# A change to a kernel

A Trainium2 kernel in raw Bass. Each change is traced through the code before it is run; then its result is given, and at the end why.

## The inputs

From the reference program:

~~~python
D_MODEL = 1024
BATCH = 1
SEQ = 1024
DEPTH = 1
A_W = D_MODEL // 2
CONV_A = 31
B_W = D_MODEL // 2
CONV_B = 3
C_HEADS = 8
C_HEAD_DIM = 64
C_W = C_HEADS * C_HEAD_DIM
Q_BLOCK = 128
M_HEADS = 4
M_HEAD_DIM = 64
M_W = M_HEADS * M_HEAD_DIM
MEM_LEN = 256
N_BRANCH = 4
ALPHA = (2.0 * DEPTH) ** 0.25
BETA = (8.0 * DEPTH) ** -0.25
LN_EPS = 1e-5
SPLITS = (
    2 * A_W, A_W,
    B_W, B_W, B_W, B_W,
    C_W, C_W, C_W, C_HEADS, C_W,
    M_W, M_W,
    N_BRANCH * D_MODEL,
)
IN_COLS = sum(SPLITS)
SPLIT_CUTS = tuple(int(c) for c in np.cumsum(SPLITS)[:-1])
kernel_name = 'hybrid_gated_conformer_shortconv_fox_memxattn'
_drawn_inputs = setup_inputs
def setup_inputs(seed: int = 0) -> dict:
    key = jax.random.key(seed)
    ks = jax.random.split(key, 20)
    f32 = jnp.float32
    nrm = lambda k, shape, scale: jax.random.normal(k, shape, f32) * scale
    return {
        'x': nrm(ks[0], (BATCH, SEQ, D_MODEL), 1.0),
        'mem': nrm(ks[1], (BATCH, MEM_LEN, D_MODEL), 1.0),
        'w_in': nrm(ks[2], (DEPTH, D_MODEL, IN_COLS), D_MODEL ** -0.5),
        'b_forget': jax.random.uniform(ks[3], (DEPTH, C_HEADS), f32, 1.0, 5.0),
        'conv_a_w': nrm(ks[4], (DEPTH, CONV_A, A_W), CONV_A ** -0.5),
        'conv_a_b': nrm(ks[5], (DEPTH, A_W), 0.02),
        'ln_a_g': 1.0 + nrm(ks[6], (DEPTH, A_W), 0.05),
        'ln_a_b': nrm(ks[7], (DEPTH, A_W), 0.02),
        'conv_b_w': nrm(ks[8], (DEPTH, CONV_B, B_W), CONV_B ** -0.5),
        'w_kv_mem': nrm(ks[9], (DEPTH, D_MODEL, 2 * M_W), D_MODEL ** -0.5),
        'mem_ln_g': 1.0 + nrm(ks[10], (D_MODEL,), 0.05),
        'mem_ln_b': nrm(ks[11], (D_MODEL,), 0.02),
        'p_a': nrm(ks[12], (DEPTH, A_W, D_MODEL), BETA * A_W ** -0.5),
        'p_b': nrm(ks[13], (DEPTH, B_W, D_MODEL), BETA * B_W ** -0.5),
        'p_c': nrm(ks[14], (DEPTH, C_W, D_MODEL), BETA * C_W ** -0.5),
        'p_m': nrm(ks[15], (DEPTH, M_W, D_MODEL), BETA * M_W ** -0.5),
        'w_out': nrm(ks[16], (DEPTH, D_MODEL, D_MODEL), BETA * D_MODEL ** -0.5),
        'ln_g': 1.0 + nrm(ks[17], (DEPTH, D_MODEL), 0.05),
        'ln_b': nrm(ks[18], (DEPTH, D_MODEL), 0.02),
    }
def setup_inputs(seed=0):
    import zlib
    import numpy as np
    out = dict(_drawn_inputs(seed))
    spreads = {}
    factors = {'mem': 5.878,
     'b_forget': 188.16,
     'conv_a_b': 64.0,
     'ln_a_g': 200.0,
     'ln_a_b': 200.0,
     'w_kv_mem': 5.636,
     'mem_ln_g': 8.0,
     'mem_ln_b': 22.44,
     'p_m': 5.514,
     'ln_b': 2.909,
     'conv_a_w': 2.865,
     'conv_b_w': 8.0,
     'p_b': 8.0,
     'p_c': 64.0}
    for name, (base, spread) in spreads.items():
        noise = np.random.default_rng([zlib.crc32(name.encode()), seed]).standard_normal(out[name].shape)
        drawn = base * np.exp(spread * noise) if base else spread * noise
        out[name] = __import__('jax').numpy.asarray(drawn.astype(out[name].dtype))
    for name, factor in factors.items():
        out[name] = (out[name] * factor).astype(out[name].dtype)
    return out
~~~

## The kernel

This version passes the check below. Parts that the changes do not touch are left out, as marked.

~~~python
from contextlib import ExitStack
import concourse.bass as bass
from concourse import mybir
F32 = mybir.dt.float32
F32R = mybir.dt.float32r
ACT = mybir.ActivationFunctionType
ALU = mybir.AluOpType
AX = mybir.AxisListType
P = 128
BIG = 1.0e30
def hybrid_mixer(nc, xT, x, mem, w_in, b_forget, conv_a_wT, conv_a_b, ln_a_g, ln_a_b, conv_b_wT,
                 w_kv_mem, mem_ln_g, mem_ln_b, p_a, p_b, p_c, p_m, w_out, ln_g, ln_b, out):
    D, T = xT.shape
    KT = D // P
    HALF = T // 2
    NT = T // P
    DT = D // P
# ... lines 18 to 25 left out
    M_W = w_kv_mem.shape[1] // 2
    M_HEADS = M_W // DH
    CT = A_W // P
    MP = M_W // P
# ... lines 30 to 32 left out
    assert A_W == B_W == C_W == CT * P and A_W & (A_W - 1) == 0 and CT == 4 and NT == 8 and MT == 2 and MP == 2
    assert KT == 8 and DT == 8
# ... lines 35 to 41 left out
    PAIRS = ([("a_v", 0), ("a_u", 0), ("a_v", 1), ("a_u", 1)]
             + [(name, i) for i in range(2) for name in ("b_c", "b_h", "b_gate", "b_b")]
             + [("g", i) for i in range(4 * DT // 2)] + [("a_gate", 0), ("a_gate", 1)])
# ... lines 45 to 64 left out
    S_M = S_C + 4 * CT
    S_P = S_M + 1
    BR_A, BR_B, BR_C, BR_M = 0, 1, 2, 3
    P_TILES = ([(BR_A, dt) for dt in range(DT)] + [(BR_B, dt) for dt in range(DT)] + [(BR_C, 0), (BR_C, 1)]
               + [(BR_M, dt) for dt in range(DT)] + [(BR_C, dt) for dt in range(2, DT)])
    S_END = S_P + len(P_TILES)
    TILE = {S_P + n: bd for n, bd in enumerate(P_TILES)}
    S_OF = {bd: s for s, bd in TILE.items()}
    IN_M = 2 * DT
    def p_k(s):
        return MP if TILE[s][0] == BR_M else CT
    OU = NT // 2
    OSEQ = [(u, p) for u in range(OU) for p in ORDER]
    NOQ = len(OSEQ)
    OSLOT = {up: j for j, up in enumerate(OSEQ)}
    O_RING = 5
    OUT_B = {1: 0, 5: 1, 6: 2, 2: 3, 7: 4, 3: 5, 4: 6}
    LAST_C = S_END - 2
    def half_no(s, h):
# ... lines 84 to 97 stand in the diff
    BASE = (nc.sbuf_base + 63) // 64 * 64
    KB = 1024
    def at_(name, shape, dt, off):
        return nc.alloc_sbuf_tensor_at(name, shape, dt, offset=BASE + off)
    KH = KT // 2
    xT_hi = at_("xT_hi", [P, 2, KT, HALF], F32R, 0)
    xT_lo = at_("xT_lo", [P, 2, KT, HALF], F32R, 32 * KB)
# ... lines 105 to 169 left out
    zm_raw = at_("zm_raw", [P, MP, T], F32, 104 * KB)
    zm_lo = at_("zm_lo", [P, MP, T], F32R, 104 * KB)
    zm_hi = at_("zm_hi", [P, MP, T], F32R, 144 * KB)
# ... lines 173 to 178 left out
    merged = at_("merged", [P, DT, T], F32, 32 * KB)
    gate_home = {s: (196, 200)[s % 2] for s in TILE}
    for dt in range(2, 6):
        gate_home[S_OF[BR_M, dt]] = 4 * dt - 8
    GATE_NO, loads = {}, {}
    for s in TILE:
# ... lines 185 to 235 left out
    g_dram = nc.dram_tensor("gate_scratch", [4 * DT, P, T], F32, kind="Internal").ap()
# ... lines 237 to 239 left out
    with ctx:
# ... lines 241 to 243 left out
        def bank(n):
            return pj[:, n, :] if n < 4 else pt[:, n - 4, :] if n < 6 else po[:, n - 6, :]
        def pt_bank(x):
            return (pt[:, 0, :], pt[:, 1, :], po[:, 1, :])[x % 3]
        def bank_x(u):
            return bank(3 * (u % 2))
        def bank_y(u):
            return bank(3 * (u % 2) + 1)
        def bank_z(u):
            return bank(3 * (u % 2) + 2)
# ... lines 254 to 312 left out
        s_add = sem("branch_added")
        s_addm = sem("memory_branch_added")
# ... lines 315 to 325 left out
        s_pjfree = sem("half_evacuated")
# ... lines 327 to 357 left out
        s_tlo = sem("pT_lo_made")
        s_pv = sem("pv_accumulated")
        s_osh = sem("o_half_shifted")
        s_oadd = sem("o_halves_added")
        s_zpre = sem("z_product_made")
        s_wor = sem("out_rows_loaded")
        s_ot = sem("out_block_sum_made")
# ... lines 365 to 368 left out
        s_obl = sem("out_block_lo_made")
# ... lines 370 to 391 left out
        UNITS = 2 * NT
# ... lines 393 to 397 left out
        TB_PAIR = 2 + 2 * TB_HEAD
# ... lines 399 to 402 left out
        PV_PAIR = 2 * (NT // 2)
        assert TB_PAIR % 2 == 0
        M_FILL = [(S_M, h, k, KT) for h in range(2) for k in range(KT)]
        M_FILL += [(s, h, k, CT) for s in range(S_P, S_P + IN_M) for h in range(2) for k in range(CT)]
# ... lines 407 to 419 left out
        def added(s):
            return (s_add, ADD_NO[s]) if s in ADD_NO else (s_addm, ADDM_NO[s])
# ... lines 422 to 427 left out
        def z_tiles(br):
            if br == BR_A:
                return [t[:, :] for t in za_hi], [t[:, :] for t in za_lo], 0
            if br == BR_B:
                return [zb_hi[:, k, :] for k in range(CT)], [zb_lo[:, k, :] for k in range(CT)], CT
            if br == BR_C:
                return [z_hi[:, k, :] for k in range(CT)], [z_lo[:, k, :] for k in range(CT)], 2 * CT
            return [zm_hi[:, k, :] for k in range(MP)], [zm_lo[:, k, :] for k in range(MP)], 3 * CT
# ... lines 436 to 442 left out
        def _(sp):
# ... lines 444 to 481 left out
            def store_z(u, home, z0, count):
                for n in range(2):
                    sp.wait_ge(s_zs, count + n + 1)
                    sp.dma_start(z_dram[z0 + n, :, :], slot[home][:, n, :]).then_inc(s_zst, 16)
            for u in range(NP - 2):
                load_pair(u + 2)
                name, i = PAIRS[u]
                if name == "b_b":
                    store_z(u, 3, CT + 2 * i, 2 * i)
                if name == "g":
# ... lines 492 to 509 stand in the diff
                if u == AG0 - 2:
                    sp.wait_ge(s_conv, CONV_OPS * CT)
                    sp.dma_start(wf_raw[:, :, :], w_in[:, col["f"]:col["f"] + HEADS].rearrange("(k p) c -> p k c", p=P)
                                 ).then_inc(s_wf, 16)
                    for t, src in ((memg[:, :], mem_ln_g), (memb[:, :], mem_ln_b),
                                   (bf[:, :], b_forget.rearrange("(h o) -> h o", o=1))):
                        sp.dma_start(t, src).then_inc(s_par, 16)
# ... lines 517 to 559 left out
            def load_p(s):
                br, dt = TILE[s]
                w = (p_a, p_b, p_c, p_m)[br]
                load_w(s, s % 2, w[:, dt * P:(dt + 1) * P].rearrange("(k p) c -> p k c", p=P), p_k(s))
            def load_gate(s):
                br, dt = TILE[s]
                home = gate_home[s]
                if home in (196, 200):
                    if s == S_P:
                        sp.wait_ge(s_pjfree, 2 * S_M)
                    elif s == S_P + 1:
                        sp.wait_ge(s_zpre, CT)
                    elif s == S_OF[BR_M, 6] or s == S_OF[BR_M, 7]:
                        sp.wait_ge(*added(S_OF[BR_M, (s - S_P) % 2]))
                    elif TILE[s - 2][0] == BR_A:
                        sp.wait_ge(s_pjfree, 2 * (s - 2) + 2)
                    else:
                        sp.wait_ge(*added(s - 2))
                    sp.dma_start(gate_at[home][:, :], g_dram[br * DT + dt, :, :]).then_inc(s_gl0[s % 2], 16)
                else:
                    sp.wait_ge(s_pj, 2 * S_OF[BR_B, DT - 1] + 2)
                    sp.dma_start(gate_at[home][:, :], g_dram[br * DT + dt, :, :]).then_inc(s_glx[home], 16)
            def load_out_block(n):
                if n in (0, 3, 5):
                    kh, nh = {0: (0, 0), 3: (1, 0), 5: (1, 1)}[n]
                    src = w_out[kh * HALF:(kh + 1) * HALF, nh * HALF:(nh + 1) * HALF].rearrange("(k p) n -> p k n", p=P)
                else:
                    src = t_dram[:, :, {1: 0, 4: 1, 6: 2, 2: 3}[n], :].rearrange("k p n -> p k n")
                sp.dma_start(ob_raw[n][:, :, :], src).then_inc(s_wo[n], 16)
            for i in range(2):
                sp.wait_ge(s_gst[i], 16 * len(GATE_PAIRS) // 2)
            for s in range(S_P, S_END + 2):
                if s < S_END:
                    load_p(s)
                if s - 2 >= S_P:
                    load_gate(s - 2)
                if s == S_P + 5:
# ... lines 597 to 620 stand in the diff
            for t in range(2):
                sp.dma_start(x_tok[:, t, :], x[t * P:(t + 1) * P, :]).then_inc(s_xtk[t], 16)
            sp.dma_start(lng_b[:, :], ln_g.partition_broadcast(P)).then_inc(s_lnp, 16)
            sp.dma_start(lnb_b[:, :], ln_b.partition_broadcast(P)).then_inc(s_lnp, 16)
            def store_tile(t):
                sp.wait_ge(s_yo, t + 1)
                sp.dma_start(out[t * P:(t + 1) * P, :], y_tok[:, t % 2, :]).then_inc(s_store[t % 2], 16)
# ... lines 628 to 641 left out
            if e < RING:
                return ring_hi[:, e, :, :], ring_lo[:, e, :, :]
            return first_hi[e - RING][:, :, :], first_lo[e - RING][:, :, :]
        def first_src(e):
            return w_pair[e // 2 % 2][:, KH:KT, e % 2 * P:(e % 2 + 1) * P]
        def first_rows(n):
            u, k = n % 2, n // 2
# ... lines 649 to 655 stand in the diff
            if p == 5:
                return o_s1[:, :, :]
            k0, n = {1: (0, 0), 6: (0, 0), 2: (KH, 0), 3: (KH, 0), 7: (0, 1), 4: (KH, 1)}[p]
            return merged[:, k0:k0 + KH, (2 * u + n) * P:(2 * u + n + 1) * P]
        O_SUM_NO = {(u, n): 4 * u + i + 1 for u in range(OU) for i, n in enumerate((1, 3, 2, 4))}
        def merged_sum(eng, ops, u, n):
            a11, a12, a21, a22, s1 = (out_src(u, p) for p in (1, 2, 7, 4, 5))
# ... lines 663 to 668 left out
            elif n == 3:
                eng.wait_ge(s_osum, O_SUM_NO[u, 1])
                dst, in0, in1, op = a21, a11, a21, ALU.subtract
            elif n == 2:
# ... lines 673 to 681 left out
        def _(pe):
# ... lines 683 to 689 left out
            def product(j):
                u, p = SEQ[j]
                if p == 1:
                    if u >= 4:
                        pe.wait_ge(s_xfree[u % 2], u // 2 - 1)
                    elif u == 2:
# ... lines 696 to 699 left out
                elif p == 2:
# ... lines 701 to 705 left out
                elif p == 5:
                    if u >= 4:
                        pe.wait_ge(s_sum, SUM_NO[u - 2, 3])
                    elif u == 2:
# ... lines 710 to 713 left out
                elif p == 6:
                    pe.wait_ge(s_copy, COPY_NO[u, 1])
                    dst = bank_x(u)
                elif p == 7:
                    pe.wait_ge(s_copy, COPY_NO[u, 6])
                    dst = bank_x(u)
                elif p == 3:
# ... lines 721 to 743 left out
            for _ in range(12):
                nc.tensor.matmul(bank(7), warm[:, 0:P], warm[:, :], start=True, stop=True)
            for k in range(KH):
                for part in range(3):
                    for g in range(4):
# ... lines 749 to 753 left out
                        nc.tensor.matmul(bank(g), w[:, g, k, :], x[:, 0, k, :], start=part == 0 and k == 0, stop=False)
            def first_half(g, q):
                h, e = g // 4, g % 4 + 4 * q
                w_h, w_l = first_w(e)
                for w, x, part in ((w_h, xT_hi, 0), (w_h, xT_lo, 1), (w_l, xT_hi, 2)):
                    for k in range(KH):
# ... lines 760 to 765 left out
                        mm = nc.tensor.matmul(bank(g), w[:, k, :], x[:, h, KH * q + k, :],
# ... lines 767 to 787 left out
            def k_steps(s, j, h, k0, k1, bank, nk=KT):
                for k in range(k0, k1):
# ... lines 790 to 793 left out
                    nc.tensor.matmul(pj[:, bank, :], w_hi[:, j % 2, k, :], hi, start=k == 0, stop=False)
                    nc.tensor.matmul(pj[:, bank, :], w_hi[:, j % 2, k, :], lo, start=False, stop=False)
                    mm = nc.tensor.matmul(pj[:, bank, :], w_lo[:, j % 2, k, :], hi, start=False, stop=k == nk - 1)
                if k1 == nk:
                    mm.then_inc(s_pj, 1)
            def p_steps(s, h, k0, k1, b):
                br, dt = TILE[s]
                hi, lo, z0 = z_tiles(br)
                nk = p_k(s)
                for k in range(k0, k1):
                    for e, piece in enumerate(pieces(nk)):
                        if h == 0 and k == piece.start:
                            pe.wait_ge(s_wlo, 2 * s + 1 + e)
                    if h == 0 and dt == 0:
                        pe.wait_ge(s_zl, z0 + k + 1)
                    nc.tensor.matmul(bank(b), w_hi[:, s % 2, k, :], hi[k][:, hs(h)], start=k == 0, stop=False)
                    nc.tensor.matmul(bank(b), w_hi[:, s % 2, k, :], lo[k][:, hs(h)], start=False, stop=False)
                    mm = nc.tensor.matmul(bank(b), w_lo[:, s % 2, k, :], hi[k][:, hs(h)], start=False,
                                          stop=k == nk - 1)
                if k1 == nk:
                    mm.then_inc(s_pj, 1)
            def stream_tile(s, j, back=3, halves=range(2)):
                for h in halves:
                    if back == 3:
                        pe.wait_ge(s_pjfree, 2 * s + h - 3)
                    elif back == 0 and h == 0:
                        pe.wait_ge(s_pjfree, 2 * s)
                    k_steps(s, j, h, 0, KT, 2 * (j % 2) + h)
            def stream_part(s, j, n0, n1):
                for n in range(n0, n1):
                    d, h, k = n // (2 * KT), n // KT % 2, n % KT
                    if k == 0:
                        pe.wait_ge(s_pjfree, 2 * (s + d) + h - 1)
                    k_steps(s + d, j + d, h, k, k + 1, h)
            def m_fill(n0, n1):
                for s, h, k, nk in M_FILL[n0:n1]:
                    if k == 0 and s == S_M:
                        pe.wait_ge(s_pjfree, 2 * s + h - 1)
                    elif k == 0 and s == S_M + 1 and h == 0:
                        pe.wait_ge(s_tlo, TB_PAIR * CT)
                    elif k == 0:
                        pe.wait_ge(s_pjfree, 2 * s + h - 2)
                    if s == S_M:
                        k_steps(s, s, h, k, k + 1, h)
                    else:
                        p_steps(s, h, k, k + 1, m_bank(s, h))
# ... lines 840 to 867 left out
            def turn(c, u):
# ... lines 869 to 871 left out
                for n, slots in enumerate(batches(i)):
                    x_ = TB_PAIR * c + tb_before(u) + n
                    if x_ >= 3:
                        pe.wait_ge(s_tlo, x_ - 2)
# ... lines 876 to 880 left out
            def weigh(c, n):
                a, top = n // (NT // 2), 2 * (n % (NT // 2)) + 1
                u = 2 * n + 1
                pe.wait_ge(s_tlo, TB_PAIR * c + tb_before(u) + len(batches(u % NT)))
                if c or n:
                    pe.wait_ge(s_oadd, PV_PAIR * c + n)
# ... lines 887 to 893 left out
            def turn_v(c):
                pe.wait_ge(s_pjfree, 8 * c + 4 if c else 6)
                for b in range(2):
                    if c:
                        pe.wait_ge(s_tlo, TB_PAIR * c + b - 1)
# ... lines 899 to 938 left out
            for c in range(MP):
# ... lines 940 to 960 left out
            pe.wait_ge(s_pjfree, 2)
# ... lines 962 to 965 left out
            pe.wait_ge(s_kvl, 2 * MP + MT)
            for c in range(CT):
                pair(c, c == CT - 1)
            TB, PV, UN = TB_PAIR * CT, PV_PAIR * CT, UNITS * CT
# ... lines 970 to 981 left out
            def mweigh(g):
                pe.wait_ge(s_tlo, TB + 2 * g + 2)
                pe.wait_ge(s_oadd, PV + 2 * g)
# ... lines 985 to 996 left out
            for w in range(2 * NT):
                m_fill(PER * w, PER * w + 5)
                pe.wait_ge(s_pn, UN // 2 + w + 1)
                pe.wait_ge(s_tlo, TB + w - 1)
# ... lines 1001 to 1005 left out
                if w % 2 == 0 and w:
                    mweigh(w // 2 - 1)
                if w + 2 < 2 * NT:
                    mscores(w + 2)
            for s in range(S_P + IN_M, LAST_C):
                for h in range(2):
                    if s == S_P + IN_M:
# ... lines 1013 to 1038 stand in the diff
                elif p == 2:
                    if u == 3:
                        pe.wait_ge(s_yk, 3)
                elif p == 7:
                    pe.wait_ge(s_ocp, 3 * u + 3)
                elif p == 3:
                    pe.wait_ge(s_ocp, 3 * u + 2)
                else:
# ... lines 1047 to 1053 stand in the diff
                    hi, lo = ob_hi[OUT_B[p]][:, k, :], ob_lo[OUT_B[p]][:, k, :]
                    nc.tensor.matmul(dst, w_h, hi, start=k == 0 and p in (1, 2, 5), stop=False, skip_group_check=True)
                    nc.tensor.matmul(dst, w_h, lo, start=False, stop=False, skip_group_check=True)
                    mm = nc.tensor.matmul(dst, w_l, hi, start=False, stop=k == KH - 1, skip_group_check=True)
                mm.then_inc(s_out_pj, 1)
            for j in range(NOQ):
                out_product(j)
# ... lines 1061 to 1070 left out
        def _(act):
# ... lines 1072 to 1155 left out
            def first_tanh(g):
                act.wait_ge(s_grp, g + 1)
                nc.scalar.activation(slot[0][:, g % 2, g // 4 * HALF:(g // 4 + 1) * HALF], bank(g), ACT.Tanh,
# ... lines 1159 to 1245 left out
            def evac_half(s, bank, h, func, scale, dst=xt):
                act.wait_ge(s_pj, 2 * s + h + 1)
                if h == 0:
                    act.wait_ge(s_pjfree, 2 * s)
                nc.scalar.activation(dst[:, h * HALF:(h + 1) * HALF], pj[:, bank, :], func, scale=scale).then_inc(s_xt, 1)
# ... lines 1251 to 1281 left out
            for c in range(MP):
# ... lines 1283 to 1289 left out
            for m in range(MT):
                act.wait_ge(s_kv, MP + m + 1)
                nc.scalar.activation(vm_stack[:, m, :, 0, :],
                                     pt[:, m, 0:M_W].rearrange("p (h d) -> p h d", d=DH), ACT.Copy).then_inc(s_kvh, 1)
            def raw_half(s, h, dst, scale):
                act.wait_ge(s_pj, 2 * s + h + 1)
                nc.scalar.activation(dst[:, h * HALF:(h + 1) * HALF], pj[:, h, :], ACT.Copy,
                                     scale=scale).then_inc(s_pjfree, 1)
            def out_shift(a, n, count, first=False):
                b, o = DH * a, DH * (1 - a)
                act.wait_ge(s_pv, count + 1)
                if not first:
                    act.wait_ge(s_oadd, count)
# ... lines 1303 to 1327 left out
            def pair(c, last):
                s = 4 * c
                for k in range(UNITS):
# ... lines 1331 to 1347 left out
                    for a, kq, kk in ((0, 9, 10), (1, 14, 15)):
                        if k == kq:
                            act.wait_ge(s_s, UNITS * c + NT * (a + 1))
                            act.wait_ge(s_pjfree, 8 * c + 8)
                            q_hi(a, q_raw, q_stack)
                        if k == kk and not last:
                            act.wait_ge(s_pjfree, 8 * c + 10)
# ... lines 1355 to 1373 left out
            act.wait_ge(s_pjfree, 2)
            q_hi(0, q_raw, q_stack)
            act.wait_ge(s_pjfree, 4)
# ... lines 1377 to 1384 left out
            TB, PV, UN = TB_PAIR * CT, PV_PAIR * CT, UNITS * CT
            def mexp(w):
                act.wait_ge(s_sp, UN + w + 1)
                if w >= 2:
                    act.wait_ge(s_tb, TB + w - 1)
# ... lines 1390 to 1394 left out
            def mturned_hi(w):
                act.wait_ge(s_tb, TB + w + 1)
                if w % 2 == 0:
                    act.wait_ge(s_pv, PV + w)
# ... lines 1399 to 1401 left out
            out_shift(1, UNITS // 2 - 1, PV - 1)
            act.wait_ge(s_zld, 16 * CT)
            act.wait_ge(s_pv, PV)
            def m_shift(g):
                act.wait_ge(s_pv, PV + 2 * g + 2)
                act.wait_ge(s_oadd, PV + 2 * g)
# ... lines 1408 to 1415 left out
            for w in range(2 * NT):
# ... lines 1417 to 1422 left out
                for s in M_SPLITS.get(w, ()):
                    split_w(s // 2, s % 2, p_k(s))
# ... lines 1425 to 1438 left out
                if w in (11, 12):
                    if w == 11:
                        act.wait_ge(s_zpre, CT)
                        act.wait_ge(s_pj, 2 * S_OF[BR_A, DT - 1] + 2)
                    for k in (2 * w - 22, 2 * w - 21):
                        nc.scalar.activation(z_hi[:, k, :], z_raw[:, k, :], ACT.Copy).then_inc(s_zh, 1)
                if w == 13:
                    act.wait_ge(s_zpre, CT + 1)
                    nc.scalar.activation(zm_hi[:, 0, :], zm_raw[:, 0, :], ACT.Copy).then_inc(s_zh, 1)
            mturned_hi(2 * NT - 1)
            m_shift(NT - 1)
            act.wait_ge(s_zpre, CT + MP)
            nc.scalar.activation(zm_hi[:, 1, :], zm_raw[:, 1, :], ACT.Copy).then_inc(s_zh, 1)
            def out_block_hi(n):
# ... lines 1453 to 1469 stand in the diff
                    nc.scalar.activation(block_bank(n, k), ob_raw[n][:, k, :], ACT.Copy, scale=0.5).then_inc(s_obc, 1)
            def out_ring_hi(j):
                u, p = OSEQ[j]
                if j >= O_RING:
                    act.wait_ge(s_out_pj, j - O_RING + 1)
                elif j == 3:
                    act.wait_ge(s_pj, 2 * S_END)
                if p in SUM_IN:
                    act.wait_ge(s_osum, O_SUM_NO[u, SUM_IN[p]])
                elif j == 0:
                    act.wait_ge(s_add, ADD_NO[S_OF[BR_C, 3]])
                    act.wait_ge(s_wlo, 2 * S_END)
# ... lines 1482 to 1485 left out
                act.wait_ge(s_out_pj, OSLOT[u, p] + 1)
                if u:
                    act.wait_ge(s_pre, 3 * (u - 1) + {1: 1, 5: 2, 6: 3}[p])
                nc.scalar.activation(o_cp[p][:, :], out_bank(u, p), ACT.Copy).then_inc(s_ocp, 1)
            def out_std(t):
                act.wait_ge(s_mvr, t + 1)
                nc.scalar.activation(rstd[:, t % 2:t % 2 + 1], mv[:, t % 2, 1:2], ACT.Sqrt,
# ... lines 1493 to 1506 stand in the diff
                        out_copy(u, p)
                    if u and p == 5:
# ... lines 1509 to 1517 stand in the diff
        @block.gpsimd
        def _(pool):
            def lo_make(j):
                u, p = SEQ[j]
                pool.wait_ge(s_rhi, j + 1)
                nc.gpsimd.tensor_tensor(ring_lo[:, j % RING, :, :], w_src(u, p), ring_hi[:, j % RING, :, :],
                                        ALU.subtract).then_inc(s_rlo, 1)
            def s_make(u, n):
# ... lines 1526 to 1533 left out
                elif n == 3:
                    pool.wait_ge(s_sadd, S_NO[u, 1])
                    dst, in0, in1, op = a21, a11, a21, ALU.subtract
                elif n == 2:
# ... lines 1538 to 1625 left out
            def z_product(c):
                pool.wait_ge(s_oadd, PV_PAIR * (c + 1))
                pool.wait_ge(s_pjfree, 8 * c + 14)
                nc.gpsimd.tensor_tensor(z_raw[:, c, :], z_raw[:, c, :], sg[:, :], ALU.mult).then_inc(s_zpre, 1)
            normalise(0, 0)
            normalise(0, 1)
            for c in range(CT):
                pair(c, c == CT - 1)
            z_product(CT - 1)
            def add_back(s):
                br, dt = TILE[s]
# ... lines 1637 to 1644 stand in the diff
                if s < S_END:
                    split_w(s, s, p_k(s))
                if s - 2 in ADD_NO:
                    add_back(s - 2)
            def out_lo(j):
                pool.wait_ge(s_orh, j + 1)
                nc.gpsimd.tensor_tensor(o_ring_lo[j % O_RING][:, :, :], out_src(*OSEQ[j]), o_ring_hi[j % O_RING][:, :, :],
# ... lines 1652 to 1663 left out
        def _(dve):
# ... lines 1665 to 1672 left out
            def result(u, p):
# ... lines 1674 to 1691 left out
                elif p == 7:
# ... lines 1693 to 1701 left out
            def glu_part(u, part):
# ... lines 1703 to 1709 left out
                elif part == 1:
# ... lines 1711 to 1718 left out
            def block_sum(k, n):
                b11, b12, b21, b22 = (ob_rows[k % 2][:, q // 2, q % 2 * HALF:(q % 2 + 1) * HALF] for q in range(4))
                if n == 0:
                    dve.wait_ge(s_wor, 64 * (k // 2 + 1))
                else:
                    dve.wait_ge(s_ot, 4 * k + n)
                dst, in0, in1 = ((b11, b12, b11), (b12, b22, b12), (b22, b22, b11), (b21, b21, b22))[n]
                nc.vector.tensor_tensor(dst, in0, in1, ALU.subtract).then_inc(s_ot, 1)
            def conv_op(ct, k):
# ... lines 1728 to 1732 left out
                elif k < CONV_OPS - 2:
# ... lines 1734 to 1738 left out
            def silu_gate(u, part):
# ... lines 1740 to 1746 left out
                elif part == 1:
# ... lines 1748 to 1786 left out
            def first_glu(g):
# ... lines 1788 to 1790 left out
                nc.vector.scalar_tensor_tensor(out=glu[:, g % 2, PAD_A + h * HALF:PAD_A + (h + 1) * HALF],
                                               in0=slot[0][:, g % 2, h * HALF:(h + 1) * HALF], scalar=1.0, in1=bank(g),
# ... lines 1793 to 1803 left out
            for u in range(2, NP):
                name, pair_i = PAIRS[u]
                before = PAIRS[u - 1][0]
                for i, p in enumerate(ORDER):
# ... lines 1808 to 1852 left out
                                                       ).then_inc(s_zs, 1)
                    if name == "b_b" and p == 4:
                        dve.wait_ge(s_prod, j + 1)
                        nc.vector.tensor_tensor(slot[3][:, 1, 0:HALF], bank_x(u), slot[1][:, 1, 0:HALF],
                                                ALU.mult).then_inc(s_xfree[1], 1)
                        dve.wait_ge(s_xfree[1], u // 2)
                        dve.wait_ge(s_xfree[0], u // 2)
# ... lines 1860 to 1868 stand in the diff
                            conv_op(n // CONV_OPS, n % CONV_OPS)
                    if (u, i) in ((16, 0), (20, 0), (AG0 - 4, 0)):
                        ct = (u - 12) // 4
                        dve.wait_ge(s_conv, CONV_OPS * (ct + 1))
                        dve.wait_ge(s_ots, 16 * KH)
                        if ct > 1:
                            dve.wait_ge(s_lsum, ct - 1)
# ... lines 1876 to 1928 left out
            def raw_evac(s, j, dst, scale=None):
                for h in range(2):
                    dve.wait_ge(s_pj, 2 * s + h + 1)
                    if scale is None:
                        nc.vector.tensor_copy(dst[:, hs(h)], pj[:, 2 * (j % 2) + h, :]).then_inc(s_pjfree, 1)
                    else:
                        nc.vector.tensor_scalar(dst[:, hs(h)], pj[:, 2 * (j % 2) + h, :], scale, None,
                                                ALU.mult).then_inc(s_pjfree, 1)
# ... lines 1937 to 1993 left out
            def out_add(a, n, dst, count):
                b = DH * a
                dve.wait_ge(s_osh, count + 1)
                nc.vector.tensor_tensor(dst[b:b + DH], po[b:b + DH, 0, 0:2 * P], otmp[b:b + DH, :],
                                        ALU.add).then_inc(s_oadd, 1)
            def gate_half(h, dst, xt_count, tanh=xt):
                dve.wait_ge(s_xt, xt_count + h + 1)
                nc.vector.scalar_tensor_tensor(out=dst[:, hs(h)], in0=tanh[:, hs(h)], scalar=1.0, in1=pj[:, h, :],
                                               op0=ALU.add, op1=ALU.mult).then_inc(s_pjfree, 1)
            def q_lo(a, src, dst, count):
                b, o = DH * a, DH * (1 - a)
                dve.wait_ge(s_stkh, count)
                nc.vector.tensor_tensor(dst[o:o + DH, a, :], src[b:b + DH, :], dst[b:b + DH, a, :],
                                        ALU.subtract).then_inc(s_stkl, 1)
            def k_lo(a, half, count):
                b, r = DH * a, DH * (a ^ half)
                dve.wait_ge(s_stkh, count)
# ... lines 2011 to 2042 left out
            def turned_lo(c, u):
                i = u % NT
                for n, slots in enumerate(batches(i)):
                    dve.wait_ge(s_thi, TB_PAIR * c + tb_before(u) + n + 1)
                    q = slice((i % 2) * P, (i % 2 + 1) * P)
                    nc.vector.tensor_tensor(
                        pT_lo[:, slots[0]:slots[-1] + 1, q],
                        pt_bank(TB_PAIR * c + tb_before(u) + n)[:, 0:len(slots) * P].rearrange("p (k q) -> p k q", q=P),
                        pT_hi[:, slots[0]:slots[-1] + 1, q], ALU.subtract).then_inc(s_tlo, 1)
            def pair(c, last):
# ... lines 2053 to 2056 left out
                for k in range(1, UNITS):
# ... lines 2058 to 2060 left out
                    if k == 1:
                        for b in range(2):
                            dve.wait_ge(s_thi, TB_PAIR * c + b + 2)
                            nc.vector.tensor_tensor(v_stack[:, :, 4 * b:4 * b + 4, 1, :].rearrange("p a k d -> p k a d"),
                                                    pt_bank(TB_PAIR * c + 1 + b).rearrange("p (k a d) -> p k a d", k=4, a=2),
                                                    v_stack[:, :, 4 * b:4 * b + 4, 0, :].rearrange("p a k d -> p k a d"),
                                                    ALU.subtract).then_inc(s_tlo, 1)
# ... lines 2068 to 2106 left out
            for m in range(MT):
                dve.wait_ge(s_kvh, 2 * MP + m + 1)
# ... lines 2109 to 2116 left out
            TB, PV, UN = TB_PAIR * CT, PV_PAIR * CT, UNITS * CT
# ... lines 2118 to 2132 left out
            def mturned_lo(w):
                dve.wait_ge(s_thi, TB + w + 1)
                q = slice((w % 2) * P, (w % 2 + 1) * P)
                nc.vector.tensor_tensor(pT_lo[:, 0:2 * MT, q], pt[:, w % 2, :].rearrange("p (k q) -> p k q", q=P),
                                        pT_hi[:, 0:2 * MT, q], ALU.subtract).then_inc(s_tlo, 1)
            def mout(g):
                m, g2 = g // (NT // 2), g % (NT // 2)
                dve.wait_ge(s_osh, PV + 2 * g + 2)
                for a in range(2):
                    b = DH * a
                    nc.vector.tensor_tensor(zm_raw[b:b + DH, m, g2 * 2 * P:(g2 + 1) * 2 * P],
                                            po[b:b + DH, 0, a * 2 * P:(a + 1) * 2 * P], otmp[b:b + DH, :],
                                            ALU.add).then_inc(s_oadd, 1)
            def mgate(m, gate):
                dve.wait_ge(s_oadd, PV + NT * (m + 1))
                nc.vector.scalar_tensor_tensor(out=zm_raw[:, m, :], in0=zm_raw[:, m, :], scalar=0.5, in1=gate[:, :],
                                               op0=ALU.mult, op1=ALU.mult).then_inc(s_zpre, 1)
            def p_half(s, h, b):
                br, dt = TILE[s]
                gate = gate_at[gate_home[s]][:, hs(h)]
                dve.wait_ge(s_pj, half_no(s, h))
                if gate_home[s] in (196, 200):
                    dve.wait_ge(s_gl0[s % 2], 16 * GATE_NO[s])
                else:
                    dve.wait_ge(s_glx[gate_home[s]], 16)
# ... lines 2158 to 2164 stand in the diff
                if s >= LAST_C:
                    dve.wait_ge(s_pjfree, half_no(s, h))
                    dve.wait_ge(*added(S_OF[BR_M, dt]))
                    nc.vector.tensor_tensor(merged[:, dt, hs(h)], merged[:, dt, hs(h)], gate, ALU.add).then_inc(s_addc, 1)
            def za_rest(k):
                dve.wait_ge(s_zh, k + 1)
                nc.vector.tensor_tensor(za_lo[k][:, :], za_raw[k][:, :], za_hi[k][:, :], ALU.subtract).then_inc(s_zl, 1)
            def out_block_lo(n):
                dve.wait_ge(s_obh, n + 1)
                for k in range(KH):
                    dve.wait_ge(s_obc, KH * n + k + 1)
                    nc.vector.tensor_tensor(ob_lo[n][:, k, :], block_bank(n, k), ob_hi[n][:, k, :],
                                            ALU.subtract).then_inc(s_obl, 1)
            mmax(0)
            mnormalise(0)
            out_add(1, UNITS // 2 - 1, z_raw[:, CT - 1, T - 2 * P:T], PV - 1)
            for w in range(2 * NT + 1):
# ... lines 2182 to 2194 left out
                for s, h in P_ENDS.get(w, ()):
                    p_half(s, h, m_bank(s, h))
# ... lines 2197 to 2208 left out
                    nc.vector.tensor_tensor(zm_lo[:, 0, :], zm_raw[:, 0, :], zm_hi[:, 0, :], ALU.subtract).then_inc(s_zl, 1)
                if w % 2 == 0 and w:
                    mout(w // 2 - 1)
                if w == NT + 1:
                    mgate(0, v_raw)
            mgate(1, g_raw)
            dve.wait_ge(s_zh, 3 * CT + 2)
# ... lines 2216 to 2232 stand in the diff
                dve.wait_ge(s_ocp, 3 * u + {1: 1, 5: 2, 6: 3}[p])
                v = x_tok[:, q, hs(h)]
                nc.vector.scalar_tensor_tensor(out=v, in0=v, scalar=ALPHA, in1=o_cp[p][:, :], op0=ALU.mult,
                                               op1=ALU.add).then_inc(s_pre, 1)
            def out_result(u, p):
                n, q, h = {2: (1, 0, 0), 7: (2, 1, 1), 3: (3, 0, 1), 4: (4, 1, 0)}[p]
                if u:
# ... lines 2240 to 2253 left out
            def out_norm(t):
# ... lines 2255 to 2259 left out
                                               in1=lng_b[:, :], op0=ALU.subtract, op1=ALU.mult).then_inc(s_t1, 1)
                dve.wait_ge(s_osd, t + 1)
                nc.vector.reciprocal(rinv[:, q, 0:1], rstd[:, q:q + 1]).then_inc(s_ors, 1)
                dve.wait_ge(s_ors, t + 1)
                dve.wait_ge(s_t1, t + 1)
                for part in ((hs(0), hs(1)) if t == NT - 1 else (slice(0, D),)):
                    nc.vector.scalar_tensor_tensor(out=y_tok[:, q, part], in0=y_tok[:, q, part], scalar=rinv[:, q, 0:1],
# ... lines 2267 to 2272 stand in the diff
                out_mean(2 * u)
                if u < OU - 1:
                    out_norm(2 * u)
                    out_result(u, 4)
                    out_mean(2 * u + 1)
                    out_norm(2 * u + 1)
            out_norm(NT - 2)
# ... lines 2280 to 2306 left out
~~~

## The check

Each version is built for the chip and then run in the instruction-level simulator with its race detector on. The run must end, and the outputs must be finite and agree with the reference within bounds. A version can fail by a data race, a semaphore race, a deadlock, NaN or inf, wrong values, a read of memory that it has not written, or a refusal by the build. The simulator fills memory that was never written with NaN and refuses most reads of bytes that still belong to an earlier tile.

## Change 1, to the kernel above

~~~diff
--- before.py
+++ after.py
@@ -84,14 +84,14 @@
         return 2 * s + h + 1 if s < LAST_C else 2 * LAST_C + 2 * h + s - LAST_C + 1
     CONV_UNITS, at = {}, 0
     for u in range(4, AG0 - 4):
-        count = (8, 8, 8, 8, 8, 8, 6, 6, 16, 16, 14, 14, 16, 16, 14, 14, 16, 16, 14, 14)[u - 4]
+        count = (4, 12, 8, 8, 8, 8, 6, 6, 16, 16, 14, 14, 16, 16, 14, 14, 16, 16, 14, 14)[u - 4]
         CONV_UNITS[u] = (at, count)
         at += count
     CONV_OPS = 2 * (CONV_A - 1)
     assert at == CONV_OPS * CT
     ADD_NO, ADDM_NO = {}, {}
     for s, (br, dt) in TILE.items():
-        if br == BR_B or br == BR_C and s < LAST_C or br == BR_M and dt % 2:
+        if br == BR_B or br == BR_C and s < LAST_C:
             ADD_NO[s] = len(ADD_NO) + 1
         elif br == BR_M:
             ADDM_NO[s] = 2 * (len(ADDM_NO) + 1)
@@ -492,18 +492,18 @@
                     sp.wait_ge(s_tanh, TANH_NO[u, 4])
                     sp.dma_start(g_dram[2 * i:2 * i + 2, :, :].rearrange("n p t -> p n t"),
                                  slot[u % 2][:, :, :]).then_inc(s_gst[u % 2], 16)
-                if u == 4 or u == 5:
-                    sp.wait_ge(s_ot, 8 * (u - 3))
-                    for k in range(2 * u - 8, 2 * u - 6):
+                if u == 3 or u == 4:
+                    sp.wait_ge(s_ot, 8 * (u - 2))
+                    for k in range(2 * u - 6, 2 * u - 4):
                         sp.dma_start(t_dram[k, :, :, :], ob_rows[k % 2][:, :, :].rearrange("p a (b c) -> p (a b) c", b=2)
                                      ).then_inc(s_ots, 16)
-                if u == 2 or u == 4:
+                if u == 2 or u == 3:
                     if u == 2:
                         sp.wait_ge(s_grp, 8)
                         sp.wait_ge(s_xbl, 12)
                     else:
                         sp.wait_ge(s_ots, 32)
-                    for k in range(u - 2, u):
+                    for k in range(2 * u - 4, 2 * u - 2):
                         for n in range(2):
                             sp.dma_start(ob_rows[k % 2][:, n, :], w_out[(k + KH * n) * P:(k + KH * n + 1) * P, :]
                                          ).then_inc(s_wor, 16)
@@ -597,24 +597,19 @@
                     sp.wait_ge(s_pj, 2 * S_M + 2)
                     for k in range(CT):
                         sp.dma_start(zb_raw[:, k, :], z_dram[CT + k, :, :]).then_inc(s_zcd, 16)
-                if s == S_OF[BR_M, 5]:
+                if s == S_OF[BR_M, 1]:
                     sp.wait_ge(s_tlo, TB_PAIR * CT + 2 * NT)
                     sp.wait_ge(s_pv, PV_PAIR * CT + 2 * NT)
                     sp.wait_ge(s_zpre, CT + MP)
                     load_out_block(0)
+                if s in (S_OF[BR_M, 3], S_OF[BR_M, 5]):
+                    load_out_block((s - S_OF[BR_M, 1]) // 2)
                 if s == S_OF[BR_C, 2]:
-                    load_out_block(1)
-                if s == S_OF[BR_C, 4]:
-                    load_out_block(2)
+                    sp.wait_ge(*added(S_OF[BR_M, 5]))
+                    load_out_block(3)
+                if s in (S_OF[BR_C, 3], S_OF[BR_C, 5]):
+                    load_out_block(4 + (s - S_OF[BR_C, 3]) // 2)
                 if s == S_OF[BR_C, 6]:
-                    sp.wait_ge(s_addm, ADDM_NO[S_OF[BR_M, 4]])
-                    sp.wait_ge(s_add, ADD_NO[S_OF[BR_M, 5]])
-                    load_out_block(3)
-                if s == S_OF[BR_C, 7]:
-                    load_out_block(4)
-                if s == S_END:
-                    load_out_block(5)
-                if s == S_END + 1:
                     sp.wait_ge(s_pj, 2 * S_OF[BR_M, DT - 1] + 2)
                     load_out_block(6)
             sp.wait_ge(s_pj, 2 * S_END)
@@ -649,7 +644,11 @@
             return (ring_hi[:, 2 * u:2 * u + 2, k, :], ring_lo[:, 2 * u:2 * u + 2, k, :],
                     w_pair[u][:, k, :].rearrange("p (n c) -> p n c", n=2))
         def block_bank(n, k):
-            return bank(4 + k if n < 4 else 2 + k % 2)
+            return bank(4 + k if n < 6 else 2 + k % 2)
+        HALF_0 = 2 * (S_P + IN_M)
+        def branch_bank(s, h):
+            n = half_no(s, h) - 1 - HALF_0
+            return (4, 5, 6, 7, 2, 3, 0, 1)[(n - 4) % 8] if 4 <= n < 20 else (2, 3, 0, 1)[n % 4]
         def out_bank(u, p):
             return bank((4 + 3 * u + {1: 0, 6: 0, 7: 0, 4: 0, 2: 1, 5: 2, 3: 2}[p]) % 8)
         def out_src(u, p):
@@ -1013,26 +1012,32 @@
                         pe.wait_ge(s_e, UN + 2 * NT)
                     elif s == S_P + IN_M + 1:
                         pe.wait_ge(s_pjfree, 2 * s - 2)
+                    elif s == S_P + IN_M + 2:
+                        pe.wait_ge(s_tlo, TB + 2 * NT)
+                    elif s == S_P + IN_M + 3:
+                        pe.wait_ge(s_oadd, PV + 2 * NT)
+                    elif TILE[s][0] == BR_M:
+                        pe.wait_ge(s_pjfree, half_no(s, h) - 8)
                     else:
-                        pe.wait_ge(s_pjfree, 2 * s + h - 3)
-                    p_steps(s, h, 0, p_k(s), 2 * ((s + 1) % 2) + h)
+                        pe.wait_ge(s_pjfree, half_no(s, h) - 4)
+                    p_steps(s, h, 0, p_k(s), branch_bank(s, h))
                     if s == S_P + IN_M and h == 0:
                         mweigh(NT - 1)
             for h in range(2):
                 for s in range(LAST_C, S_END):
-                    pe.wait_ge(s_pjfree, 2 * s + h - 3)
-                    p_steps(s, h, 0, CT, 2 * ((s + 1) % 2) + h)
+                    pe.wait_ge(s_pjfree, half_no(s, h) - 4)
+                    p_steps(s, h, 0, CT, branch_bank(s, h))
             def out_product(j):
                 u, p = OSEQ[j]
                 if p == 1:
                     if u == 2:
                         pe.wait_ge(s_obl, KH * 7)
+                    elif u == 1:
+                        pe.wait_ge(s_pjfree, 2 * S_END)
                     elif u == 3:
                         pe.wait_ge(s_yk, 1)
                 elif p == 5:
-                    if u == 1:
-                        pe.wait_ge(s_pjfree, 2 * S_END)
-                    elif u >= 2:
+                    if u >= 2:
                         pe.wait_ge(s_yk, 4 * (u - 1))
                 elif p == 6:
                     pe.wait_ge(s_ocp, 3 * u + 1)
@@ -1047,7 +1052,7 @@
                     pe.wait_ge(s_yk, 4 * u + 2)
                 pe.wait_ge(s_orl, j + 1)
                 if u == 0:
-                    pe.wait_ge(s_obl, max(16, KH * (OUT_B[p] + 1)))
+                    pe.wait_ge(s_obl, KH * (7 if p == 4 else 6))
                 dst = out_bank(u, p)
                 for k in range(KH):
                     w_h, w_l = o_ring_hi[j % O_RING][:, k, :], o_ring_lo[j % O_RING][:, k, :]
@@ -1453,17 +1458,16 @@
                 act.wait_ge(s_wo[n], 16)
                 if n == OUT_B[3]:
                     act.wait_ge(s_pj, 2 * S_OF[BR_M, DT - 1] + 2)
-                elif n == OUT_B[4]:
+                elif n == 6:
                     act.wait_ge(s_pj, 2 * S_END)
                 nc.scalar.activation(ob_hi[n][:, :, :], ob_raw[n][:, :, :], ACT.Copy, scale=0.5).then_inc(s_obh, 1)
             def out_block_copy(n):
                 for k in range(KH):
                     if n == 0:
-                        act.wait_ge(s_zpre, CT + MP)
-                        act.wait_ge(s_pjfree, 2 * S_OF[BR_B, DT - 1] + 2)
-                    elif n < 4:
+                        act.wait_ge(s_pjfree, HALF_0 + 16)
+                    elif n < 6:
                         act.wait_ge(s_obl, KH * (n - 1) + k + 1)
-                    elif n == 4 and k < 2:
+                    elif k < 2:
                         act.wait_ge(s_pjfree, 2 * S_END)
                     else:
                         act.wait_ge(s_obl, KH * n + k - 1)
@@ -1493,14 +1497,18 @@
                                      bias=eps[:, 0:1]).then_inc(s_osd, 1)
             for s in range(S_P + IN_M + 2, S_END):
                 split_w(s // 2, s % 2, p_k(s))
-                if S_END - 5 <= s:
-                    out_block_hi(s - (S_END - 5))
-                if S_END - 5 <= s < S_END - 1:
-                    out_block_copy(s - (S_END - 5))
+                if s in (S_OF[BR_M, 5], S_OF[BR_M, 7]):
+                    out_block_hi((s - S_OF[BR_M, 5]) // 2)
+                n = s - S_OF[BR_C, 2]
+                if n in (0, 2, 3, 4, 5):
+                    out_block_copy(max(n - 1, 0))
+                if n in (1, 2, 3, 5):
+                    out_block_hi({1: 2, 2: 3, 3: 4, 5: 5}[n])
             for j in range(O_RING):
                 out_ring_hi(j)
-                if j == 2:
-                    out_block_copy(4)
+                if j == 0:
+                    out_block_copy(5)
+            out_block_hi(6)
             for u in range(OU):
                 for p in ORDER:
                     if p in (1, 5, 6):
@@ -1509,9 +1517,8 @@
                         out_std(2 * u - 1)
                     if OSLOT[u, p] + O_RING < NOQ:
                         out_ring_hi(OSLOT[u, p] + O_RING)
-                    if u == 0 and p in (5, 6):
-                        out_block_hi(p)
-                        out_block_copy(p)
+                    if (u, p) == (0, 5):
+                        out_block_copy(6)
                     if p == 4:
                         out_std(2 * u)
             out_std(NT - 1)
@@ -1637,8 +1644,8 @@
                 pool.wait_ge(s_pjfree, 2 * s + 2)
                 if br == BR_C and dt >= 2:
                     pool.wait_ge(*added(S_OF[BR_M, dt]))
-                elif br in (BR_C, BR_M):
-                    pool.wait_ge(s_add, ADD_NO[S_OF[BR_C if br == BR_M and dt < 2 else BR_B, dt]])
+                elif br == BR_C:
+                    pool.wait_ge(s_add, ADD_NO[S_OF[BR_B, dt]])
                 nc.gpsimd.tensor_tensor(merged[:, dt, :], merged[:, dt, :], gate_at[gate_home[s]][:, :],
                                         ALU.add).then_inc(s_add, 1)
             for s in range(S_P, S_END + 2):
@@ -1860,9 +1867,9 @@
                         nc.vector.scalar_tensor_tensor(out=slot[3][:, 1, :], in0=slot[3][:, 1, :], scalar=0.5,
                                                        in1=slot[0][:, 1, :], op0=ALU.mult, op1=ALU.mult
                                                        ).then_inc(s_zs, 1)
-                    if u in (3, 5) and 2 <= i < 6:
-                        for n in range(2):
-                            block_sum(u - 3 + (i - 2) // 2, i % 2 * 2 + n)
+                    if u in (3, 4) and i < 3:
+                        for n in range(3 * i, min(3 * i + 3, 8)):
+                            block_sum(2 * (u - 3) + n // 4, n % 4)
                     if u in CONV_UNITS:
                         first, count = CONV_UNITS[u]
                         for n in range(first + count * i // 7, first + count * (i + 1) // 7):
@@ -2158,7 +2165,7 @@
                 dst = merged[:, dt, hs(h)] if br == BR_A else gate
                 nc.vector.scalar_tensor_tensor(out=dst, in0=gate, scalar=1.0, in1=bank(b), op0=ALU.add,
                                                op1=ALU.mult).then_inc(s_pjfree, 1)
-                if br == BR_M and dt % 2 == 0:
+                if br == BR_M:
                     dve.wait_ge(s_pjfree, 2 * s + h + 1)
                     dve.wait_ge(s_add, ADD_NO[S_OF[BR_C if dt < 2 else BR_B, dt]])
                     nc.vector.tensor_tensor(merged[:, dt, hs(h)], merged[:, dt, hs(h)], gate, ALU.add).then_inc(s_addm, 1)
@@ -2216,17 +2223,16 @@
             nc.vector.tensor_tensor(zm_lo[:, 1, :], zm_raw[:, 1, :], zm_hi[:, 1, :], ALU.subtract).then_inc(s_zl, 1)
             for s in range(S_P + IN_M, LAST_C):
                 for h in range(2):
-                    p_half(s, h, 2 * ((s + 1) % 2) + h)
-                if s >= S_OF[BR_C, 2]:
-                    out_block_lo(s - S_OF[BR_C, 2])
+                    p_half(s, h, branch_bank(s, h))
+                if s >= S_OF[BR_C, 2] - 1:
+                    out_block_lo(s - S_OF[BR_C, 2] + 1)
             for h in range(2):
                 for s in range(LAST_C, S_END):
-                    p_half(s, h, 2 * ((s + 1) % 2) + h)
+                    p_half(s, h, branch_bank(s, h))
                 if h == 0:
                     for n in (1, 3, 2):
                         merged_sum(dve, nc.vector, 0, n)
-            for n in range(4, 7):
-                out_block_lo(n)
+                    out_block_lo(5)
             def with_copy(u, p):
                 q, h = {1: (0, 0), 5: (1, 1), 6: (0, 1)}[p]
                 dve.wait_ge(s_xtk[q], 16 * (u + 1))
@@ -2267,6 +2273,8 @@
                                                    in1=lnb_b[:, part], op0=ALU.mult, op1=ALU.add).then_inc(s_yo, 1)
             for u in range(OU):
                 for p in (1, 5, 6):
+                    if (u, p) == (0, 6):
+                        out_block_lo(6)
                     with_copy(u, p)
                 for p in (2, 7, 3):
                     out_result(u, p)
~~~

### Trace

1. Hunks in order.
   - Conv counts: units 4 and 5 become 4 and 12.
   - `ADD_NO`: odd memory tiles move to `ADDM_NO`.
   - SP row traffic (`s_ot`, `s_ots`, `s_wor`, `ob_rows`) moves to u=2,3,4.
   - `load_out_block` moves earlier.
   - `block_bank` uses banks 4-7 for n<6; `branch_bank` is new.
   - PE waits (`s_pjfree`, `s_tlo`, `s_oadd`, `s_obl`) change.
   - ACT block hi/copy order and waits change.
   - Pool `add_back` drops memory tiles.
   - DVE block sums go to u=3,4, every memory tile is added on DVE, and `out_block_lo` moves.

2. Conv counts. 4+12 equals 8+8, so the running `at` from u=6 on is unchanged and the 240 assert holds. The slices `count * i // 7` end at count for i=6.

3. Row blocks. SP at u=2 loads k=0,1: 4 DMAs, `s_wor`=64. DVE at u=3 runs n=0-2, 3-5, 6-7, which gives block_sum(0,0..3),(1,0..3). Those with n=0 wait 64, the others `4 * k + n`. SP at u=3 waits `s_ot` 8, stores k=0,1, waits `s_ots` 32 and then loads k=2,3 into the same `ob_rows[k % 2]`. DVE at u=4 waits 128 and reaches `s_ot` 16. SP at u=4 stores k=2,3 and `s_ots` ends at 64 = 16*KH. Can DVE u=4, i=0 wait on an SP that waits on DVE? SP u=3 first needs pair 3's weight buffer, and DVE has already done all of pair 3. The body of `load_pair` is left out; no cycle shows.

4. Add semaphores. `ADDM_NO` gives M0=2, M1=4, ..., M7=16, with two `s_addm` increments per tile, both halves on DVE in order. Pool skips memory tiles through `if s - 2 in ADD_NO`. Every user goes through `added(s)` or now names B and C only: M1 waits `ADD_NO` of C1, M2.. wait B, and pool's C2.. wait `added(M dt)`. Each chain on `merged[:, dt]` is closed. Could M1 on DVE hang on pool's C1 add? Pool does it after split_w of M1, which PE needs before M1 reaches DVE anyway. Gates at 196/200: M7 waits `added(M1)`, now addm 4, after both in-place halves were read.

5. Parity of the first bank. Is `branch_bank` n=0 a free bank? The z product for pair 3 waits `s_pjfree` 38, and load_gate(S_P) waits 2*S_M for the same halves, so S_M=19 and S_P=20. The old expression gave tile 36 (C0) banks 2,3 and C1 banks 0,1. The new one gives (2,3,0,1) for n=0..3, identical, with waits unchanged.

6. Memory tiles, n=4..19, banks 4,5,6,7,2,3,0,1 repeated. M0 (4,5 = pt) waits `s_tlo` TB+16, the last mturned_lo read. M1 (6,7 = po) waits `s_oadd` PV+16: mout adds 2 for each of 8 groups. `m_bank` is left out; any fill bank is already evacuated by C1's `s_pjfree` 2*s-2. M2 n=8 bank 2 waits half_no-8 = HALF_0+1, half 0 evacuated. n=12 bank 4 waits half 4, and n=19 bank 1 waits half 11, also bank 1.

7. C2 onward. n=20 is bank 2, whose last user is n=16; half_no-4 = HALF_0+17 covers it. n=24 follows 20. Last pair: halves are numbered 28 (C6,h0), 29 (C7,h0), 30, 31, with banks 2,3,0,1, each behind n-4. DVE calls the same `branch_bank`, and its increments arrive in `half_no` order.

8. Block copies. copy(0) writes banks 4-7 and waits `HALF_0 + 16`, halves 0..15. Banks 4-7 are used by n=4-7 and 12-15 only, so they are all drained. The dropped `s_zpre` wait is covered through PE's M0/M1 waits. Copies 1..5 wait bank by bank for `KH * (n - 1) + k + 1`. copy(6) goes to banks 2,3 after `s_pjfree` 2*S_END; k=2 waits obl 25, k=3 waits 26, the matching reads.

9. ACT/DVE/PE cycle. ACT order: hi0 at M5, hi1 at M7, copy0 at C2, hi2 at C3, copy1+hi3 at C4, copy2+hi4 at C5, copy3 at C6, copy4+hi5 at C7. DVE: lo0 after M7, lo1 after C2, ..., lo4 after C5, lo5 after the h=0 halves. lo1 waits for ACT at C4, whose split can at most need PE done with C2, and DVE has released C2. lo4 waits for ACT at C7, needing PE at C5, also released. SP load_p(C7) sits behind load_gate(C4), which waits for C2's add; pool has it. No cycle.

10. Tail. ACT ring_hi(0) needs the C3 add and all w splits, then copy(5) frees lo5. PE's h=1 halves of C6 and C7 wait only for `s_pjfree` of C5's halves, which DVE has released, so ring_hi(3)'s `s_pj` 2*S_END is met. hi(6) gives `s_obh` 7 in order. ACT copies out (0,1), (0,5), then copy(6); DVE does with_copy (0,1), (0,5), then lo6. PE (0,4) waits obl 28. Nothing circular.

11. Output banks. u=0 uses 4,5,6 after obl 24, i.e. lo0..5 done. u=1 p=1 is bank 7, p=2 bank 0, p=5 bank 1. The 2*S_END wait now sits at p=1, ahead of all three. u=2 p=1 on bank 2 waits obl 28, behind lo6.

12. Earlier loads. Blocks 1 and 2 move from C2, C4 to M3, M5. Their addresses are in left-out lines. Block 0's waits (`s_tlo`, `s_pv`, `s_zpre`) precede them in SP order, covering attention buffers. Block 3 now waits `added(M5)`, addm 12, which also covers M2-M4 since DVE issues those increments in order behind waits. Block 6 keeps its `s_pj` wait on M7, hi(5) keeps its M7 wait and hi(6) its 2*S_END wait. SP reaches C2 and waits for M5's add after M5's gate was loaded, so no hang. Whether blocks 1, 2 or the hi/lo tiles of 0, 1, 2, 4, 5 overlay something still read cannot be told from the printed lines.

13. A DMA is only done at its full count, as the Trainium skill's DMA page says; `act.wait_ge(s_wo[n], 16)` uses one semaphore per block, so early loads do not mix.

14. Weighing. Every printed count closes. The riskiest new access is copy(0) into banks 4-7 amid the branch tiles, closed by `act.wait_ge(s_pjfree, HALF_0 + 16)`. The remaining risk is an address overlap of an earlier block load or hi write, which would be a data race. The forecast is a pass.

Verdict before the run: it passes the check (chance of passing: 77 in 100).

### Result

The version passed the check. It also gave the right result on a Trainium2 chip.

## Why change 1 passed

A near version deadlocked:

~~~text
DeadlockException: Deadlock detected!
simulate(): machine quiescent with 10 timeline(s) still parked — deadlock:
  Core 0: SP is stuck at I-559 (DMACopy, kernel.py:588): memory_branch_added (Sem173) is 8 and must be >= 12. Everything found on this core that adds to it has run; DVE I-13502 (TensorTensor, kernel.py:2171) is the last in program order.
  Core 0: ACT is stuck at I-9527 (EventSemaphore, just before kernel.py:1157): w_raw_loaded1 (Sem182) is 368 and must be >= 384. SP I-561 (DMACopy, kernel.py:446) would add 16, but comes 1 instruction after I-559, where SP is stuck; 2 more instructions would add to it.
[cut]
~~~

From that version to this one:

~~~diff
--- before.py
+++ after.py
@@ -1645,6 +1645,6 @@
                 if br == BR_C and dt >= 2:
                     pool.wait_ge(*added(S_OF[BR_M, dt]))
-                elif br in (BR_C, BR_M):
-                    pool.wait_ge(s_add, ADD_NO[S_OF[BR_C if br == BR_M and dt < 2 else BR_B, dt]])
+                elif br == BR_C:
+                    pool.wait_ge(s_add, ADD_NO[S_OF[BR_B, dt]])
                 nc.gpsimd.tensor_tensor(merged[:, dt, :], merged[:, dt, :], gate_at[gate_home[s]][:, :],
                                         ALU.add).then_inc(s_add, 1)
@@ -2166,5 +2166,5 @@
                 nc.vector.scalar_tensor_tensor(out=dst, in0=gate, scalar=1.0, in1=bank(b), op0=ALU.add,
                                                op1=ALU.mult).then_inc(s_pjfree, 1)
-                if br == BR_M and dt % 2 == 0:
+                if br == BR_M:
                     dve.wait_ge(s_pjfree, 2 * s + h + 1)
                     dve.wait_ge(s_add, ADD_NO[S_OF[BR_C if dt < 2 else BR_B, dt]])
~~~

The easiest place to break is the count on `s_addm`. With odd memory tiles out of `ADD_NO`, all eight take numbers in `ADDM_NO`, 2, 4, ... 16, so `sp.wait_ge(*added(S_OF[BR_M, 5]))` asks for 12. Pool adds only `if s - 2 in ADD_NO`, so it no longer adds any memory tile. The line that keeps it right is DVE's `if br == BR_M:`, which adds and increments once per half: M0 to M5 give 12, M7 reaches 16.

The near version kept `if br == BR_M and dt % 2 == 0:`. Only M0, M2, M4 and M6 were added: 4 × 2 = 8. Its message says exactly that: `memory_branch_added` "is 8 and must be >= 12", with DVE's TensorTensor the last adder in program order. SP is stuck at a DMACopy, the load of block 3 behind that wait, and ACT starves for `w_raw_loaded1`, whose next load is one instruction after SP's stop. The odd tiles' gate products would also have been missing from `merged`. The Pool branch that differs is inert, since `add_back` is not called for memory tiles. The deciding rule comes from the code and the message: a threshold must not exceed what its producers add before the waiter's own later work is needed.

The trace in hindsight. The forecast was right. Step 4 decides it: it numbers M0=2 to M7=16, has both halves incremented on DVE, and notes that Pool skips memory tiles; step 12 reuses addm 12 for block 3. Step 3's order around `load_pair`, step 6's `m_bank` and step 12's buffer addresses rested on left-out lines. The pass settles step 12's open overlap doubt for the simulator, and the right result on the chip agrees. Step 14 named copy(0) as the riskiest access; its guard `act.wait_ge(s_pjfree, HALF_0 + 16)` does cover halves 0 to 15, but the near run broke on the add count instead.

To carry over. When a change moves tiles from one numbering dictionary and semaphore to another, check that the new engine's condition covers every tile numbered there and that the increments before each wait sum to its threshold.
